# A change to a kernel

A Trainium2 kernel in Tile. Each change is traced through the code before it is run; then its result is given, and at the end why.

## The inputs

From the reference program:

~~~python
D_MODEL = 1024
BATCH = 1
SEQ = 256
DEPTH = 1
HEAD_DIM = 64
N_ATTN_HEADS = (D_MODEL // 2) // HEAD_DIM
ATTN_WIDTH = N_ATTN_HEADS * HEAD_DIM
MOBA_BLOCK = 256
MOBA_TOPK = 3
Q_CHUNK = 128
SGU_WIDTH = D_MODEL // 2
N_SGU_GROUPS = 8
SGU_GROUP_DIM = SGU_WIDTH // N_SGU_GROUPS
SGU_CHUNK = 128
D_FF = 4 * D_MODEL
N_MOD = 6
IN_WIDTH = 3 * ATTN_WIDTH + 2 * SGU_WIDTH + 2 * D_MODEL
EPS = 1e-6
_first_inputs = first_inputs
_narrow_inputs = first_inputs
DEPTH_2 = 2
GRID_W = 64
CTX_LEN = 256
MLA_HEADS = 8
Q_LORA = 256
KV_LORA = 128
QK_NOPE = 64
QK_ROPE = 32
V_HEAD = 64
QK_HEAD = QK_NOPE + QK_ROPE
ROPE_BASE = 10000.0
Q_BLOCK = 128
FNET_GROUPS = 4
FNET_GROUP_DIM = 64
FNET_C = FNET_GROUPS * FNET_GROUP_DIM
CONV_C = 256
CONV_W = 31
N_BRANCH = 3
PEER_HEADS = 8
N_KEYS = 128
N_EXPERTS = N_KEYS * N_KEYS
D_KEY = 128
PEER_TOPK = 16
PEER_CHUNK = 128
KV_IN = KV_LORA + QK_ROPE
REST_SPLITS = [Q_LORA, Q_LORA + FNET_C, Q_LORA + FNET_C + 2 * CONV_C]
def setup_inputs(seed=0):
    out = dict(first_inputs(seed))
    for name, value in second_inputs(seed + 1).items():
        if name != "x":
            out[name + "_2"] = value
    return out
def setup_inputs(seed=0):
    import zlib
    import numpy as np
    out = dict(_drawn_inputs(seed))
    spreads = {}
    factors = {'ctx_2': 8.0,
     'c_ctx_2': 8.0,
     'b_mod_2': 8.0,
     'g_norm1_2': 8.0,
     'g_ckv_2': 8.0,
     'w_ukv_2': 4.322,
     'g_cq_2': 8.0,
     'w_uq_2': 8.0,
     'g_qn_2': 8.0,
     'g_kn_2': 8.0,
     'b_dw_2': 8.0,
     'g_cln_2': 8.0,
     'b_cln_2': 8.0,
     'wb_attn_2': 4.219,
     'g_norm2_2': 8.0,
     'w_query_2': 3.843,
     'sub_keys_2': 3.848,
     'u_tab_2': 4.317,
     'v_tab_2': 3.868}
    for name, (base, spread) in spreads.items():
        noise = np.random.default_rng([zlib.crc32(name.encode()), seed]).standard_normal(out[name].shape)
        drawn = base * np.exp(spread * noise) if base else spread * noise
        out[name] = jnp.asarray(drawn.astype(out[name].dtype))
    for name, factor in factors.items():
        out[name] = (out[name] * factor).astype(out[name].dtype)
    return out
~~~

## The kernel

This version passes the check below. Parts that the changes do not touch are left out, as marked.

~~~python
import copy
from contextlib import contextmanager
import numpy as np
import concourse.bass as bass
import concourse.tile as tile
from concourse import mybir
F32 = mybir.dt.float32
FR = mybir.dt.float32r
BF = mybir.dt.bfloat16
I32 = mybir.dt.int32
U32 = mybir.dt.uint32
AF = mybir.ActivationFunctionType
OP = mybir.AluOpType
AX = mybir.AxisListType
PSUM = bass.MemoryType.PSUM
D = 1024
T = 256
EPS = 1e-6
NEG = -1.0e30
NPICK = 128
NCAND = 112
GATHER = (0,)
# ... lines 23 to 28 stand in the diff
DENSE = ((2, (2, 2, 1)), (2, (2, 2, 2)))
def _cols(v):
    v = np.asarray(v).reshape(-1, 128)
    return v.T
def _chunks(w, nk, cw):
    K, N = w.shape
    a = w.reshape(K // (128 * nk), nk, 128, N // cw, cw).transpose(3, 0, 2, 1, 4)
    return np.ascontiguousarray(a.reshape(N // cw, K // (128 * nk), 128, nk * cw))
def _dft():
    s = np.arange(256)
    ang = 2.0 * np.pi * ((s[:, None] * s[None, :]) % 256) / 256.0
    ct = np.cos(ang) / 16.0
    st = -np.sin(ang) / 16.0
    d = np.arange(64)
    a2 = 2.0 * np.pi * ((d[:, None] * d[None, :]) % 64) / 64.0
    bd = np.zeros((128, 256))
    for b in range(2):
        bd[b * 64:b * 64 + 64, b * 64:b * 64 + 64] = np.cos(a2) / 8.0
# ... lines 47 to 60 left out
def _consts():
# ... lines 62 to 64 left out
    mask = np.concatenate([m, np.zeros((128, 128)), m], 1)
    iota = np.broadcast_to(p[None, :], (128, 128))
    return np.ascontiguousarray(
        np.concatenate([ident, mask, iota, _dft(), _rope()], 1).astype(np.float32))
# ... lines 69 to 71 left out
def _layout(inp):
# ... lines 73 to 87 left out
    add("b_ada", _cols(f["b_ada"][0]))
# ... lines 89 to 93 left out
    for l in range(2):
        s = str(l)
        add("b_mod" + s, _cols(f["b_mod_2"][l]))
# ... lines 97 to 130 left out
        a["wb_fc" + s] = np.ascontiguousarray(np.concatenate(
            [_chunks(f["wb_fnet_2"][l], 2, 256), _chunks(f["wb_conv_2"][l], 2, 256)], 3))
        a["w_out" + s] = _chunks(f["w_out_2"][l], 4, 256)
        a["w_query" + s] = _chunks(f["w_query_2"][l], 4, 256)
        sk = f["sub_keys_2"][l]
        k = np.zeros((128, 8, 256), np.float32)
        for p in range(2):
            k[p * 64:p * 64 + 64, :, p * 128:p * 128 + 128] = sk[:, p].transpose(2, 0, 1)
        a["keys" + s] = np.ascontiguousarray(k.reshape(128, 2, 1024).transpose(1, 0, 2))
        u = f["u_tab_2"][l]
        if l in GATHER:
            a["u" + s] = u
        a["uT" + s] = np.ascontiguousarray(
            u.reshape(128, 128, 8, 128).transpose(0, 3, 2, 1).reshape(128, 128, 1024))
        a["v" + s] = f["v_tab_2"][l]
    return a
class Net:
    def __init__(self, nc, tc, A, wp, cst, pp):
# ... lines 149 to 155 stand in the diff
        self.rank, self.credit = 0, 0.0
        self.low, self.turn, self.ahead, self.hbufs = "V", 0, 0, 1
    def view(self, side):
        v = copy.copy(self)
        v.side = side
        return v
    def ranked(self, steps):
        if not self.rank:
            return next(steps, "end")
        with self.tc.high_priority(offset=self.rank):
            return next(steps, "end")
    def advance(self):
        got = self.ranked(self.steps)
        if isinstance(got, str):
            self.past.add(got)
        return got
    def between(self, work, side, word):
        while word not in side.past:
            got = side.advance()
            self.credit += SHARE[len(side.past) % 2][got is None]
            while self.credit >= 1.0:
                self.credit -= 1.0
                if self.ranked(work) == "end":
                    return
    def until(self, word):
        while word not in self.past:
            self.advance()
    def alongside(self, lead, side, rate):
        credit = 0.0
        while True:
# ... lines 186 to 190 left out
            credit += rate[min(len(side.past), len(rate) - 1)]
            while credit >= 1.0:
                credit -= 1.0
                side.advance()
    def alone(self, lead):
        while self.ranked(lead) != "end":
            pass
# ... lines 198 to 203 left out
    def tile(self, shape, dt=F32, tag=None, bufs=1):
        return self.sb.tile(shape, dt, name=tag, tag=tag, bufs=bufs)
    @contextmanager
    def scope(self, name):
        old = self.sb
        with self.tc.tile_pool(name=name, bufs=1, side=self.side, reuse_waits="tile") as p:
# ... lines 210 to 213 left out
    def psum(self, name):
        with self.tc.tile_pool(name=name, bufs=1, space=PSUM, reuse_waits="tile") as p:
            yield p
    def ps(self, shape=(128, 512), role="ps"):
        p, tag, n = self.roles.get(role, self.roles["ps"])
        return p.tile(list(shape), F32, name=tag, tag=tag, bufs=n)
# ... lines 220 to 224 left out
    def setup(self):
        nc, A = self.nc, self.A
        self.cols = self.cp.tile([128, A["cols"].shape[1]], F32, name="cols")
        self.cst = self.cp.tile([128, C_N], F32, name="cst")
        nrow = A["rows"].shape[0]
        self.rows = self.cp.tile([128, nrow], F32, name="rows")
        self.xT = self.cp.tile([128, 8, T], F32, name="xT")
        self.cT = self.cp.tile([128, 8, T], F32, name="cT")
# ... lines 233 to 240 left out
        for n in (1024, 256):
            t = self.cp.tile([128, 128], F32, name=f"ones{n}")
# ... lines 243 to 245 left out
        self.iota16b = self.cp.tile([128, 16, 16], BF, name="iota16b")
        nc.vector.tensor_copy(self.iota16b, self.bc(io[:, :16], 1, [128, 16, 16]))
        self.eye32 = self.cp.tile([128, 32, 32], BF, name="eye32")
# ... lines 249 to 251 left out
    def bc(ap, axis, shape):
        v = ap.rearrange("p (o a) -> p o a", o=1) if axis == 1 else ap.rearrange("p (a o) -> p a o", o=1)
        return v.to_broadcast(shape)
    def wload(self, ap, n=1024):
        t = self.wp.tile([128, 1024], F32, name="w", tag="w", bufs=3)
        self.nc.sync.dma_start(t[:, :n], ap)
        return t
    def wload_a(self, ap, n):
        if not self.ahead:
            return self.wload(ap, n)
        t = self.tile([128, 768], F32, tag="wa", bufs=2)
        self.nc.sync.dma_start(t[:, :n], ap)
        return t
    def wsplit(self, ap, n=1024, lo_eng=None):
        nc = self.nc
        w = self.wload(ap, n)
        hi = self.wp.tile([128, 1024], FR, name="wh", tag="wh", bufs=3)
        lo = self.wp.tile([128, 1024], FR, name="wl", tag="wl", bufs=3)
# ... lines 270 to 275 stand in the diff
        mm = self.nc.tensor.matmul
        mm(out, a[0], b[0], start=start, stop=False, skip_group_check=True)
        mm(out, a[0], b[1], start=False, stop=False, skip_group_check=True)
        mm(out, a[1], b[0], start=False, stop=stop, skip_group_check=True)
    def mm_feat(self, ps, ap, src, k0, nk, first, last, off=0, n=1024):
        hl = ap if isinstance(ap, tuple) else self.wsplit(ap, n)
        hv, lv = [z[:, off:off + nk * 256].rearrange("p (k c) -> p k c", k=nk) for z in hl]
        for j in range(2):
            s = slice(j * 128, j * 128 + 128)
            for k in range(nk):
                self.mm3(ps[:, j * 256:j * 256 + 256], (hv[:, k, s], lv[:, k, s]),
                         (src[0][:, k0 + k, :], src[1][:, k0 + k, :]), first and j == 0 and k == 0,
                         last and j == 1 and k == nk - 1)
    def proj_feat(self, w, src, nk):
        ps = self.ps()
        nb = w.shape[0]
        for b in range(nb):
            self.mm_feat(ps, w[b], src, b * nk, nk, b == 0, b == nb - 1)
            yield self.step
        return ps
    def proj_tok(self, w, hT):
        ps = self.ps()
        for b in range(2):
            hi, lo = self.wsplit(w[b])
            hv, lv = [z.rearrange("p (k c) -> p k c", k=4) for z in (hi, lo)]
            for tt in range(2):
                s = slice(tt * 128, tt * 128 + 128)
                for k in range(4):
                    self.mm3(ps[:, tt * 256:tt * 256 + 256], (hT[0][:, 4 * b + k, s], hT[1][:, 4 * b + k, s]),
                             (hv[:, k, :], lv[:, k, :]), b == 0 and tt == 0 and k == 0, b == 1 and tt == 1 and k == 3)
            yield self.step
        return ps
    def mods_start(self, name, cname, M):
        nc = self.nc
        ca = self.ca[cname] = self.cp.tile([128, 8, 32], F32, name="ca" + name)
        nc.vector.memset(ca, 0.0)
# ... lines 312 to 320 stand in the diff
                for i in range(2):
                    j = 2 * h + i
                    mul = nc.tensor.matmul(ps[32 * j:32 * j + 32, :], ca[:, k, :], t[h][:, i * 512:i * 512 + 512],
                                           start=(k == 0), stop=(k == 7), skip_group_check=True,
                                           tile_position=(0, 32 * j))
# ... lines 326 to 345 stand in the diff
        t = self.cp.tile([128, 8], F32, name="gs" + g)
        self.nc.vector.scalar_tensor_tensor(t, scale, 1.0, self.col(g, 0, 8), op0=OP.add, op1=OP.mult)
        return t
    def rsqrt(self, r, v, t):
        nc = self.nc
        nc.scalar.activation(t, v, AF.Sqrt)
        nc.vector.reciprocal(r, t)
        nc.vector.tensor_tensor(t, r, r, op=OP.mult)
        nc.vector.scalar_tensor_tensor(t, t, -0.5, v, op0=OP.mult, op1=OP.mult)
        nc.vector.scalar_tensor_tensor(r, t, 1.5, r, op0=OP.add, op1=OP.mult)
    def rstd_b(self, x, nk, n):
        nc = self.nc
        ps = self.ps((128, T))
        for i in range(nk // 2):
            sq = self.mt().rearrange("p (a b) -> p a b", a=2)
            nc.scalar.activation(sq, x[:, 2 * i:2 * i + 2, :], AF.Square)
            for j in range(2):
# ... lines 363 to 368 left out
    def split_tile(self, tag, nk, bufs=1):
        return (self.tile([128, nk, T], FR, tag=tag + "h", bufs=bufs),
                self.tile([128, nk, T], FR, tag=tag + "l", bufs=bufs))
    def norm_mod(self, x, gs, sh, out=None):
# ... lines 373 to 375 left out
        for k in range(8):
            t = self.tile([128, T], F32, tag="nt", bufs=self.dbl)
            nc.vector.scalar_tensor_tensor(t, x[:, k, :], gs[:, k:k + 1], r, op0=OP.mult, op1=OP.mult)
            nc.scalar.activation(hi[:, k, :], t, AF.Identity, bias=sh[:, k:k + 1])
# ... lines 380 to 382 left out
    def split_from(self, hi, lo, src):
        self.nc.scalar.activation(hi, src, AF.Copy)
        self.nc.vector.tensor_tensor(lo, src, hi.bitcast(F32), op=OP.subtract)
    def resid(self, x, ps, f, gate, xin=None):
# ... lines 387 to 395 left out
    def transpose_into(self, ps, src):
        n = src.shape[0]
        self.nc.tensor.transpose(ps, src, self.ident[:n, :n])
# ... lines 399 to 406 left out
    def block1_mix(self, x):
        nc, A = self.nc, self.A
        shift, scale = yield from self.mod("a", 0, 0)
        hT = self.norm_mod(x, self.gs(scale, "g_mix"), shift)
        W = A["w_in"]
        m32 = x
        v = self.tile([128, 2, 512], F32, tag="v1")
        uv = self.tile([128, 8, T], F32, tag="uvqk")
        u, vs = uv[:, 0:4, :], uv[:, 4:8, :].rearrange("p (t a) b -> p t (a b)", t=2)
        for c in range(2):
            ps = yield from self.proj_tok(W[8 + c], hT)
            nc.scalar.activation(vs[:, :, c * 256:c * 256 + 256], ps.rearrange("p (a b) -> p a b", a=2),
                                 AF.Gelu_apprx_tanh)
        for c in range(2):
            self.act_pair(u, c, (yield from self.proj_feat(W[6 + c], hT, 4)), AF.Gelu_apprx_tanh)
        yT = self.split_tile("o", 4)
        self.sgu(u, vs, yT)
        for c in range(2):
            ps = yield from self.proj_tok(W[4 + c], hT)
            nc.scalar.activation(v[:, :, c * 256:c * 256 + 256], ps.rearrange("p (a b) -> p a b", a=2), AF.Copy)
        for c in range(4):
            pg = yield from self.proj_feat(W[14 + c], hT, 4)
            sg = self.mt()
# ... lines 430 to 436 stand in the diff
        sig = self.tile([128, 8, T], F32, tag="sgsig")
# ... lines 438 to 446 stand in the diff
            pr = slice(2 * c, 2 * c + 2)
            ps = yield from self.proj_feat(A["w_pa"][c], oT, 4)
            t = self.mt()
            nc.vector.tensor_tensor(t, ps, self.flat(sig[:, pr, :]), op=OP.mult)
            nc.vector.tensor_tensor(t, t, self.flat(m32[:, pr, :]), op=OP.add)
            self.split_from(self.flat(m[0][:, pr, :]), self.flat(m[1][:, pr, :]), t)
        for c in range(4):
            self.resid(x, (yield from self.proj_feat(A["w_out"][c], m, 4)), c, gate, A["xT"])
    def block1_ffn(self):
        with self.scope("b1f"), self.psum("acc") as pool:
            yield from self._block1_ffn(self.xT, pool)
    def _block1_ffn(self, x, pool):
        nc, A = self.nc, self.A
        shift = (yield from self.mod("a", 1, 0))[1]
        scale, gate = yield from self.mod("a", 2, 0)
        hT = self.norm_mod(x, self.gs(scale, "g_ffn"), shift)
        acc = pool.tile([128, 8, T], F32, name="acc")
        ps = yield from self.proj_feat(A["w_ff1"][0], hT, 4)
        for i in range(16):
# ... lines 466 to 469 left out
            self.split_from(self.flat(hl[0]), self.flat(hl[1]), r)
            if i + 1 < 16:
                ps = yield from self.proj_feat(A["w_ff1"][i + 1], hT, 4)
            for j in range(2):
                hi, lo = self.wsplit(A["w_ff2"][2 * i + j])
                for d in range(8):
                    s = slice(d * 128, d * 128 + 128)
# ... lines 477 to 479 left out
        self.add_acc(x, acc, gate)
        r = self.rstd_b(x, 8, 1024)
        for k in range(8):
            nc.vector.scalar_tensor_tensor(x[:, k, :], x[:, k, :], self.col("g_final", k), r,
                                           op0=OP.mult, op1=OP.mult)
    def add_acc(self, x, acc, g):
        for d in range(8):
            self.nc.vector.scalar_tensor_tensor(x[:, d, :], acc[:, d, :], g[:, d:d + 1], x[:, d, :],
                                                op0=OP.mult, op1=OP.add)
    def softmax_rows(self, p, src, scale):
        nc = self.nc
        st = self.tile([128, 4], F32, tag="st", bufs=4)
        nc.vector.tensor_reduce(st[:, 0:1], src, axis=AX.X, op=OP.max)
        nc.vector.tensor_scalar(st[:, 1:2], st[:, 0:1], -scale, None, op0=OP.mult)
        nc.scalar.activation(p, src, AF.Exp, bias=st[:, 1:2], scale=scale, accum_out=st[:, 2:3])
        nc.vector.reciprocal(st[:, 3:4], st[:, 2:3])
        nc.vector.tensor_scalar(p, p, st[:, 3:4], None, op0=OP.mult)
# ... lines 497 to 529 stand in the diff
        k = st.shape[1]
        w = self.tile([128, 2, 16], F32, tag="rstw", bufs=2)
        self.nc.vector.tensor_scalar(w[:, 0, :k], st, 1.0 / n, EPS, op0=OP.mult, op1=OP.add)
        self.rsqrt(st, w[:, 0, :k], w[:, 1, :k])
    def sgu(self, u, vs, yT):
        nc, A = self.nc, self.A
        sg = self.tile([128, 8, T], F32, tag="sgsig")
        ws = self.flat(sg[:, 0:4, :]).rearrange("p (a b) -> p a b", a=8)
        nc.scalar.dma_start(ws.rearrange("p a b -> p (a b)"), A["w_sgu"])
        nc.gpsimd.affine_select(ws, ws, pattern=[[0, 8], [1, 128]], compare_op=OP.is_ge, fill=0.0, base=0,
                                channel_multiplier=-1)
        bs = self.flat(sg[:, 4:6, :]).rearrange("p (a b) -> p a b", a=4)
        b = A["b_sgu"]
        for e in range(2):
            nc.scalar.dma_start(bs[e * 64:e * 64 + 64], bass.AP(
                tensor=b.tensor, offset=b.offset + e * 128, ap=[[0, 64], [256, 4], [1, 128]]))
        gr = self.flat(sg[:, 6:8, :])
        g = A["g_sgu"]
# ... lines 548 to 555 left out
        for f in range(4):
            ps = self.ps((128, T))
            for e in range(2):
                g = 2 * f + e
                for tt in range(2):
                    nc.tensor.matmul(ps[e * 64:e * 64 + 64, tt * 128:tt * 128 + 128],
                                     vs[:, tt, g * 64:g * 64 + 64], ws[:, g, :], start=True, stop=True,
                                     skip_group_check=True)
# ... lines 564 to 567 left out
            self.split_from(yT[0][:, f, :], yT[1][:, f, :], z)
# ... lines 569 to 601 left out
    def latent(self, l, kps, qps):
# ... lines 603 to 620 left out
        for f in range(3 if qps is not None else 1):
            pt = self.ps((128, T), "pt")
            for tt in range(2):
                self.transpose_into(pt[:, tt * 128:tt * 128 + 128], cn[:, tt, f * 128:f * 128 + 128])
            g = self.col("g_ckv" + s) if f == 0 else self.col("g_cq" + s, f - 1)
            nc.vector.tensor_scalar(cT[:, f, :], pt, g, None, op0=OP.mult)
        return cT, cn, st
    def four_keys(self, l, lat, rope, hh, kT, v):
# ... lines 629 to 631 left out
        wk = self.wload_a(A["w_ukv" + s][hh, 0], 512)
        for tt in range(2):
# ... lines 634 to 641 left out
            ps = self.ps(role="sc")
# ... lines 643 to 645 left out
            nc.scalar.activation(v[:, tt], pv[:, :, 64:128], AF.Copy)
# ... lines 647 to 651 left out
    def four_queries(self, l, lat, rope, hh, qT):
# ... lines 653 to 655 left out
        wq = self.wload_a(A["w_uq" + s][hh, 0], 768)
        for tt in range(2):
# ... lines 658 to 660 left out
            ps = self.ps((128, 384), "sc")
# ... lines 662 to 673 left out
    def heads_T(self, src, dst, t0, g):
        pt = self.ps(role="pt")
        for h in range(4):
            self.transpose_into(pt[0:96, h * 128:h * 128 + 128], src[:, h, :])
        self.nc.vector.tensor_scalar(dst[0:96, :, t0:t0 + 128], pt[0:96].rearrange("p (h t) -> p h t", h=4), g,
                                     None, op0=OP.mult)
    def attend(self, qT, keys, oT, hh):
        nc = self.nc
        nk = 2 * len(keys)
        for p2 in range(2):
            hp = 2 * hh + p2
            po_t = self.ps((128, T), "po")
            for e in range(2):
                yield None
                h = 2 * p2 + e
                pT = self.tile([128, nk, T], F32, tag="cpq", bufs=self.cpqs)
                for qt in range(2):
                    ps = self.ps((128, nk * 128), "sc")
                    for i, (kT, _) in enumerate(keys):
                        nc.tensor.matmul(ps[:, i * 256:i * 256 + 256], qT[0:96, h, qt * 128:qt * 128 + 128],
                                         kT[0:96, h, :], start=True, stop=True, skip_group_check=True)
                    p = self.tile([128, nk * 128], F32, tag="prob", bufs=2)
                    self.softmax_rows(p, ps, 96.0 ** -0.5)
                    pt = self.ps((128, nk * 128), "pt")
                    for b in range(nk):
                        self.transpose_into(pt[:, b * 128:b * 128 + 128], p[:, b * 128:b * 128 + 128])
                    nc.scalar.activation(pT[:, :, qt * 128:qt * 128 + 128],
                                         pt.rearrange("p (b t) -> p b t", b=nk), AF.Copy)
                r = slice(e * 64, e * 64 + 64)
                for b in range(nk):
                    nc.tensor.matmul(po_t[r, :], keys[b // 2][1][:, b % 2, h, :], pT[:, b, :], start=(b == 0),
                                     stop=(b == nk - 1), skip_group_check=True)
            o = self.tile([128, T], F32, tag="ao")
            nc.scalar.activation(o, po_t, AF.Copy)
            self.split_from(oT[0][:, hp, :], oT[1][:, hp, :], o)
    def fourier(self, zf, fT):
# ... lines 710 to 713 left out
        for k in range(2):
# ... lines 715 to 718 left out
            nc.scalar.activation(self.flat(ab[k]), ps, AF.Copy)
        ps = self.ps()
        for k in range(2):
            n = 0
            for tt in range(2):
                for i in range(2):
                    nc.tensor.matmul(ps[:, k * 256:k * 256 + 256], ab[k][:, tt, i * 128:i * 128 + 128],
                                     ct[:, tt, i, :], start=(n == 0), stop=(n == 3), skip_group_check=True)
                    n += 1
        f32 = self.mt()
        nc.scalar.activation(f32, ps, AF.Copy)
        self.split_from(self.flat(fT[0]), self.flat(fT[1]), f32)
    def conv(self, l, up, acc, cvT):
# ... lines 732 to 747 left out
        for c in range(2):
            nc.vector.tensor_tensor(acc[:, c, :], acc[:, c, :], r, op=OP.mult)
            nc.scalar.activation(acc[:, c, :], acc[:, c, :], AF.Silu, bias=self.col("b_cln" + s, c),
                                 scale=self.col("g_cln" + s, c))
        self.split_from(cvT[0], cvT[1], acc)
    def keys_only(self, l, x, m, kc, vc):
        with self.scope("keys"):
            shift, scale = yield from self.mod(l, 0, m)
            hT = self.norm_mod(x, self.gs(scale, "g_norm1" + str(l)), shift)
            ps = yield from self.proj_tok(self.A["w_in" + str(l)][0], hT)
            cp = self.tile([128, 2, 256], F32, tag="cp1")
            self.nc.scalar.activation(self.flat(cp), ps, AF.Copy)
            lat = self.latent(l, cp, None)
            for hh in range(2):
                yield from self.four_keys(l, lat, None, hh, kc[:, 4 * hh:4 * hh + 4, :], vc[:, :, 4 * hh:4 * hh + 4, :])
# ... lines 763 to 765 left out
    def _mixer(self, l, x, m, given, own, xin):
        nc, A, s = self.nc, self.A, str(l)
        shift, scale = yield from self.mod(l, 0, m)
        hT = self.norm_mod(x, self.gs(scale, "g_norm1" + s), shift)
        W = A["w_in" + s]
        cp = self.tile([128, 2, 2, 256], F32, tag="cpq", bufs=self.cpqs)
        for i in range(2):
            ps = yield from self.proj_tok(W[i], hT)
            nc.scalar.activation(self.flat(cp[:, i]), ps, AF.Copy)
        rope = self.rope_tables(l) if own else None
        if self.ahead:
            zf, cacc = self.tile([128, 2, T], F32, tag="zf"), self.tile([128, 2, T], F32, tag="cacc")
        else:
            zq = self.tile([128, 4, T], F32, tag="q4")
            zf, cacc = zq[:, 0:2, :], zq[:, 2:4, :]
        up = self.tile([128, 2, T + 30], F32, tag="up")
        nc.vector.memset(up, 0.0)
        ca, sg = self.mt(), self.mt()
        nc.scalar.activation(ca, (yield from self.proj_feat(W[3], hT, 4)), AF.Copy)
        nc.scalar.activation(sg, (yield from self.proj_feat(W[4], hT, 4)), AF.Sigmoid)
        nc.vector.tensor_tensor(up[:, :, 15:15 + T], ca.rearrange("p (a b) -> p a b", a=2),
                                sg.rearrange("p (a b) -> p a b", a=2), op=OP.mult)
        nc.scalar.activation(self.flat(zf), (yield from self.proj_feat(W[2], hT, 4)), AF.Copy)
        lat = self.latent(l, cp[:, 0], cp[:, 1])
        sig = self.tile([128, 8, T], F32, tag="sig")
        m32 = x if xin is not None else self.tile([128, 8, T], F32, tag="m32")
        oT = self.split_tile("o", 4)
# ... lines 793 to 800 stand in the diff
                    kx = self.tile([128, 4, T], F32, tag="k4", bufs=self.hbufs)
                    vx = self.tile([128, 2, 4, 64], F32, tag="v4", bufs=self.hbufs)
                    keys = [(kc[:, hs, :], vc[:, :, hs, :]), (kx, vx)]
                else:
                    keys = [(kc[:, hs, :], vc[:, :, hs, :])]
                yield from self.four_keys(l, lat, rope, hh, *keys[-1])
                yield from self.four_queries(l, lat, rope, hh, qT)
                yield from self.attend(qT, keys, oT, hh)
        def branches():
            for c in range(4):
                self.act_pair(sig, c, (yield from self.proj_feat(W[5 + c], hT, 4)), AF.Sigmoid)
            for g in range(2):
                bT = self.split_tile("fc", 2)
                if g == 0:
                    self.fourier(zf, bT)
                else:
                    yield from self.conv(l, up, cacc, bT)
                for c in range(4):
                    sg = self.mt()
                    nc.scalar.activation(sg, (yield from self.proj_feat(W[9 + 4 * g + c], hT, 4)), AF.Sigmoid)
                    ps = self.ps()
                    self.mm_feat(ps, A["wb_fc" + s][c, 0][:, g * 512:g * 512 + 512], bT, 0, 2, True, True, n=512)
                    mv = self.flat(m32[:, 2 * c:2 * c + 2, :])
                    if g == 0:
                        nc.vector.tensor_tensor(mv, ps, sg, op=OP.mult)
                    else:
                        nc.vector.tensor_tensor(sg, ps, sg, op=OP.mult)
                        nc.vector.tensor_tensor(mv, mv, sg, op=OP.add)
                    yield self.step
# ... lines 830 to 836 stand in the diff
        mT = self.split_tile("h", 8)
        for c in range(4):
            pr = slice(2 * c, 2 * c + 2)
            ps = yield from self.proj_feat(A["wb_attn" + s][c], oT, 4)
            t = self.mt()
            nc.vector.tensor_tensor(t, ps, self.flat(sig[:, pr, :]), op=OP.mult)
            nc.vector.tensor_tensor(t, t, self.flat(m32[:, pr, :]), op=OP.add)
            self.split_from(self.flat(mT[0][:, pr, :]), self.flat(mT[1][:, pr, :]), t)
        for c in range(4):
            self.resid(x, (yield from self.proj_feat(A["w_out" + s][c], mT, 4)), c, gate, xin)
    def top16(self, a, vals, idx, clobber=True):
        nc = self.nc
        nc.vector.max(vals[:, 0:8], a)
        nc.vector.max_index(idx[:, 0:8], vals[:, 0:8], a)
        b = a if clobber else self.tile([128, 128], F32, tag="t16", bufs=2)[:, :a.shape[1]]
        nc.vector.match_replace(b, vals[:, 0:8], a, -3.0e38)
        nc.vector.max(vals[:, 8:16], b)
        nc.vector.max_index(idx[:, 8:16], vals[:, 8:16], b)
    def route(self, l, hT, outs):
        nc, A, s = self.nc, self.A, str(l)
        q = self.tile([128, 8, T], F32, tag="q")
        for c in range(4):
            self.act_pair(q, c, (yield from self.proj_feat(A["w_query" + s][c], hT, 4)), AF.Copy)
# ... lines 860 to 866 left out
        for tt in range(2):
            v16 = self.tile([128, 8, 2, 16], F32, tag="v16")
            i16 = self.tile([128, 8, 2, 16], U32, tag="i16")
            for hp in range(4):
                yield None
                ps = self.ps()
                for e in range(2):
                    h = 2 * hp + e
                    nc.tensor.matmul(ps[:, e * 256:e * 256 + 256], q[:, h, tt * 128:tt * 128 + 128],
                                     keys[h // 4][:, h % 4, :], start=True, stop=True, skip_group_check=True)
                sc = self.mt().rearrange("p (a b) -> p a b", a=4)
                nc.scalar.activation(self.flat(sc), ps, AF.Copy)
                for e in range(2):
                    yield None
                    for p in range(2):
                        self.top16(sc[:, 2 * e + p, :], v16[:, 2 * hp + e, p, :], i16[:, 2 * hp + e, p, :])
# ... lines 883 to 930 left out
    def gather_route(self, l, x, m):
# ... lines 932 to 936 left out
        with self.scope("route"):
            routes = self.routes(keep)
            shift = (yield from self.mod(l, 1, m))[1]
            scale = (yield from self.mod(l, 2, m))[0]
            hT = self.norm_mod(x, self.gs(scale, "g_norm2" + s), shift)
            for tt in range(2):
                for f in range(2):
                    ps = self.ps()
                    for k in range(4):
                        for i in range(2):
                            nc.tensor.matmul(ps[:, k * 128:k * 128 + 128],
                                             hT[i][:, 4 * f + k, tt * 128:tt * 128 + 128].bitcast(F32),
                                             self.ident, start=(i == 0), stop=(i == 1), skip_group_check=True)
                    nc.scalar.activation(ht[tt][:, f * 512:f * 512 + 512], ps, AF.Copy)
# ... lines 951 to 967 left out
    def gather(self, s, x, gcol, picks):
        nc, A = self.nc, self.A
        for tt in range(2):
            eidi, eidT, ht, gate = picks[tt]
            sc = self.tile([128, 128], F32, tag="sdot")
            for k in range(128):
                ut, _ = self.fetch(A["u" + s], eidi[:, k:k + 1])
                j = self.tile([128, 512], F32, tag="gz", bufs=2).bitcast(BF)
                nc.vector.scalar_tensor_tensor(j, ut, 1.0, ht, op0=OP.mult, op1=OP.mult,
                                               accum_out=sc[:, k:k + 1])
                yield None
            act = self.tile([128, 128], F32, tag="act")
            nc.scalar.activation(act, sc, AF.Gelu_apprx_tanh)
# ... lines 981 to 985 left out
            for q in range(2):
                ga = self.ps()
                for b in range(4):
# ... lines 989 to 993 left out
                    for m in range(8):
# ... lines 995 to 1000 left out
                        for e in range(2):
                            for n in range(2):
                                c = 64 * n + 32 * e
                                mul = nc.tensor.matmul(ga[c:c + 32, :], Z[:, e, m, :],
                                                       vt[e][0][:, n * 512:n * 512 + 512], start=(mm == 0),
                                                       stop=(mm == 31), skip_group_check=True, tile_position=(0, c))
# ... lines 1007 to 1010 left out
                nc.scalar.activation(g, ga, AF.Copy)
# ... lines 1012 to 1020 left out
    def peer_dense(self, l, x, m, ahead, units):
        nc, A, s = self.nc, self.A, str(l)
        with self.scope("peerd"):
# ... lines 1024 to 1026 left out
            shift = (yield from self.mod(l, 1, m))[1]
            scale, gcol = yield from self.mod(l, 2, m)
            with self.scope("early") as early:
                pre = [early.tile([128, 16, T], F32, name="G", tag="G", bufs=units[0]) for _ in range(ahead)]
                with self.scope("route") as rp:
# ... lines 1032 to 1036 left out
                    for tt in range(2):
                        ts = slice(tt * 128, tt * 128 + 128)
                        i12, gate = routes[tt]
                        pt = self.ps((128, 384))
                        for p in range(2):
                            self.transpose_into(pt[:, p * 128:p * 128 + 128], i12[:, p, :])
                        self.transpose_into(pt[:, 256:384], gate.rearrange("p h k -> p (h k)"))
                        for p in range(2):
                            nc.vector.tensor_copy(iT[:, p, ts], pt[:, p * 128:p * 128 + 128])
                        nc.vector.tensor_copy(gT[:, ts], pt[:, 256:384])
# ... lines 1047 to 1052 left out
    def dense(self, s, hT, iT, gp, pre, pools, units, x, gcol):
# ... lines 1054 to 1068 left out
        def gate_rows(q, t0, n):
# ... lines 1070 to 1072 left out
            isl = slice(q * NI, q * NI + NI)
            for u in range(t0, t0 + n, TG):
                ps = self.ps(role="pt")
                for v in range(u, u + TG, TB):
# ... lines 1077 to 1079 left out
                    ts = slice(v, v + TB)
# ... lines 1081 to 1085 left out
                    for j in range(TB):
                        o = (v - u + j) * NI
                        for i in range(3):
                            nc.tensor.matmul(ps[:, o:o + NI], ohB[:, :, j], A3[:, i, :, j], start=(i == 0),
                                             stop=(i == 2), skip_group_check=True)
                pv = ps.rearrange("p (t h i) -> p h i t", h=2, i=16)
                for h in range(2):
                    nc.scalar.activation(G[2 * q + h][:, :, u:u + TG], pv[:, h], AF.Copy)
        def scores(j, a, role):
            ps = self.ps(role=role)
            for e in range(2):
                hi, lo = self.wsplit(A["uT" + s][2 * j + e])
                for k in range(8):
                    ks = slice(k * 128, k * 128 + 128)
# ... lines 1100 to 1103 left out
        def weights(j, a):
# ... lines 1105 to 1108 left out
            self.split_from(wh, wl, a)
            return wh, wl
        def outputs(j, wh, wl):
            for e in range(2):
                i = 2 * j + e
                hi, lo = self.wsplit(A["v" + s][i * 128:i * 128 + 128, :], lo_eng=nc.gpsimd)
                es = slice(e * 256, e * 256 + 256)
                for d in range(8):
                    ds = slice(d * 128, d * 128 + 128)
# ... lines 1118 to 1125 left out
        with self.psum("pre") as pool:
            self.roles["pre"] = (pool, "pre", 2)
# ... lines 1128 to 1135 left out
        with self.psum("acc") as pool:
            acc = pool.tile([128, 8, T], F32, name="acc")
            yield from score_of(0)
            for j in range(NP):
                w = weights(j, A2[j])
                yield from score_of(j + 1)
                yield from outputs(j, *w)
                for q in range(1, 4):
                    n = 16 * q - start[q]
                    if start[q] <= j < 16 * q:
                        gate_rows(q, (j - start[q]) * (T // n), T // n)
            self.add_acc(x, acc, gcol)
    def dump(self, name, t):
        if "dbg_" + name in self.A:
            self.nc.sync.dma_start(self.A["dbg_" + name], t.rearrange("p a b -> p (a b)"))
    def context(self, pool, kc, vc):
        self.rank = RANK[2]
        self.roles = {"ps": (pool, "psc", 2), "pt": (pool, "ptc", 1), "po": (pool, "poc", 1)}
        yield from self.mixer(0, self.cT, 1, lambda: (kc, vc), False, self.A["cT"])
        yield "mixed"
        self.dump("c1", self.cT)
        self.roles = {"ps": (self.pp, "gacc", 1)}
        with self.scope("peer"):
            picks = yield from self.gather_route(0, self.cT, 1)
            yield "routed"
            self.rank = 0
            gcol = (yield from self.mod(0, 2, 1))[1]
            with self.scope("gather"):
                yield from self.gather("0", self.cT, gcol, picks)
        self.dump("c2", self.cT)
        with self.scope("kv1") as p:
            self.vc1 = p.tile([128, 2, 8, 64], F32, name="vc1")
            yield from self.keys_only(1, self.cT, 1, self.cT, self.vc1)
            yield "keys"
    def run(self):
# ... lines 1171 to 1176 stand in the diff
        with self.scope("kv0") as kp:
            kc, vc = kp.tile([128, 8, T], F32, name="kc0"), kp.tile([128, 2, 8, 64], F32, name="vc0")
# ... lines 1179 to 1184 stand in the diff
                self.between(work, c, "routed")
# ... lines 1186 to 1191 stand in the diff
            self.dump("x0", self.xT)
            with self.psum("pa") as pool:
                self.roles.update(sc=(pool, "sc", 2), pt=(pool, "ptx", 1), po=(pool, "po", 1))
                self.ahead, self.mts, self.hbufs, self.dbl = MIX[0]
                self.low = LOW[2]
                self.alongside(self.mixer(0, self.xT, 0, lambda: (kc, vc), True), c, PACE[2])
            self.dump("x1", self.xT)
        self.low = LOW[3]
        self.mts, self.dbl = 4, 2
        self.roles = main
        self.alongside(self.peer_dense(0, self.xT, 0, *DENSE[0]), c, PACE[3])
        self.dump("x2", self.xT)
        self.roles = dict(main)
        with self.psum("pa") as pool:
# ... lines 1206 to 1211 stand in the diff
            self.alongside(self.mixer(1, self.xT, 0, given, True), c, PACE[4])
        self.dump("x3", self.xT)
        c.until("end")
        self.roles = main
        self.low = LOW[5]
        self.alone(self.peer_dense(1, self.xT, 0, *DENSE[1]))
        with self.scope("out"):
            self.store()
    def store(self):
        nc, A = self.nc, self.A
        for tt in range(2):
            o = self.tile([128, 1024], F32, tag="out", bufs=2)
            for f in range(2):
                ps = self.ps()
                for k in range(4):
                    self.transpose_into(ps[:, k * 128:k * 128 + 128],
                                        self.xT[:, 4 * f + k, tt * 128:tt * 128 + 128])
                nc.scalar.activation(o[:, f * 512:f * 512 + 512], ps, AF.Copy)
            nc.sync.dma_start(A["out"][tt * 128:tt * 128 + 128, :], o)
def build(nc, tc, A):
    with tc.tile_pool(name="cst", bufs=1) as cst, tc.tile_pool(name="wp", bufs=1) as wp, \
            tc.tile_pool(name="pp", bufs=1, space=PSUM) as pp:
        Net(nc, tc, A, wp, cst, pp).run()
# ... lines 1235 to 1250 left out
~~~

## The check

Each version is built for the chip and then run in the instruction-level simulator with its race detector on. The run must end, and the outputs must be finite and agree with the reference within bounds. A version can fail by a data race, a semaphore race, a deadlock, NaN or inf, wrong values, a read of memory that it has not written, or a refusal by the build. The simulator fills memory that was never written with NaN and refuses most reads of bytes that still belong to an earlier tile. Tile gives a tile its slot at its first write; tiles of one tag take their slots in the order in which the code first writes them, while other ready work may be reordered; a deadlock over slots is found when the kernel is built.

## Change 1, to the kernel above

~~~diff
--- before.py
+++ after.py
@@ -23,6 +23,7 @@
 PACE = ((1, 1, 1), (1, 2, 1.4), (1, 1, 1.0), (1, 1.3, 1.0), (1, 1, 0.8))
 LOW = (("P", "V"), "VP", "V", "V", "VP", "V")
 MIX = ((1, 2, 1, 1), (0, 4, 1, 2))
+MODS = (0.4, 0.1, 0.3)
 RANK = (0, 0, 0)
 SHARE = ((0.3, 1.0), (0.5, 1.2))
 MTS = (3, 2)
@@ -149,7 +150,7 @@
         self.nc, self.tc, self.A = nc, tc, A
         self.wp, self.cp, self.pp, self.sb = wp, cst, pp, None
         self.side = "left"
-        self.roles = {"ps": (pp, "ps", 2), "pt": (pp, "pg", 1), "po": (pp, "gacc", 1)}
+        self.roles = {"ps": (pp, "ps", 2), "pt": (pp, "pg", 1), "po": (pp, "ps", 2), "mods": (pp, "gacc", 1)}
         self.step, self.mark, self.mts = None, None, 4
         self.M, self.ca, self.cpqs = {}, {}, 1
         self.steps, self.past, self.dbl = None, set(), 2
@@ -270,6 +271,11 @@
         self.step = nc.scalar.activation(hi[:, :n], w[:, :n], AF.Copy)
         self.turn += 1
         eng = lo_eng or (nc.gpsimd if self.low[self.turn % len(self.low)] == "P" else nc.vector)
+        bg = self.ahead_mods
+        bg["credit"] += bg["rate"]
+        while bg["credit"] >= 1.0:
+            bg["credit"] -= 1.0
+            next(bg["steps"], None)
         eng.tensor_tensor(lo[:, :n], w[:, :n], hi[:, :n].bitcast(F32), op=OP.subtract)
         return hi, lo
     def mm3(self, out, a, b, start, stop):
@@ -312,9 +318,9 @@
         nc.scalar.activation(ca[:, :, 0:M], self.col(cname, 0, 8 * M).rearrange("p (k m) -> p k m", m=M), AF.Silu)
     def mods(self, w, bias, ca, M, g):
         nc = self.nc
-        out = self.M[bias, g] = self.cp.tile([128, M, 16], F32, name=f"mod_{bias}{g}")
+        out = self.cp.tile([128, M, 16], F32, name=f"mod_{bias}{g}")
         bp = COLS[bias][0]
-        ps = self.ps()
+        ps = self.ps(role="mods")
         for k in range(8):
             t = [self.wload(w[k, :, 2 * g + h, :]) for h in range(2)]
             for h in (1, 0):
@@ -326,20 +332,24 @@
             yield None
         r = self.wp.tile([128, 1024], F32, name="w", tag="w", bufs=3)[:, 0:512]
         nc.scalar.activation(r, ps, AF.Copy)
-        p2 = self.ps()
+        p2 = self.ps(role="mods")
         for b in range(4):
             nc.tensor.transpose(p2[:, b * 128:b * 128 + 128], r[:, b * 128:b * 128 + 128], self.ident)
         pv = p2.rearrange("p (b j m) -> p j b m", b=4, j=4)
         bv = self.cols[:, bp + g * 16:bp + g * 16 + 16].rearrange("p (j b) -> p j b", j=4)
         for m in range(M):
             nc.vector.tensor_tensor(out[:, m, :].rearrange("p (j b) -> p j b", j=4), pv[:, :, :, m], bv, op=OP.add)
-    def mod(self, l, g, m):
-        key = ("b_ada" if l == "a" else f"b_mod{l}", g)
-        if key not in self.M:
+        self.M[bias, g] = out
+    def vectors(self):
+        for l, g in ((0, 0), ("a", 0), (0, 1), (0, 2), ("a", 1), ("a", 2), (1, 0), (1, 1), (1, 2)):
             if l == "a":
                 yield from self.mods(self.A["w_ada"], "b_ada", self.ca["c"], 1, g)
             else:
                 yield from self.mods(self.A[f"w_mod{l}"], f"b_mod{l}", self.ca["c2"], 2, g)
+    def mod(self, l, g, m):
+        key = ("b_ada" if l == "a" else f"b_mod{l}", g)
+        while key not in self.M:
+            yield next(self.ahead_mods["steps"])
         v = self.M[key][:, m, :]
         return v[:, 0:8], v[:, 8:16]
     def gs(self, scale, g):
@@ -430,7 +440,6 @@
             nc.scalar.activation(sg, pg, AF.Sigmoid)
             ps = yield from self.proj_feat(A["w_ps"][c], yT, 4)
             nc.vector.tensor_tensor(self.flat(m32[:, 2 * c:2 * c + 2, :]), ps, sg, op=OP.mult)
-        yield from self.mod("a", 1, 0)
         qk = self.tile([128, 8, T], F32, tag="uvqk")
         for c in (0, 2, 1, 3):
             self.act_pair(qk, c, (yield from self.proj_feat(W[c], hT, 4)), AF.Copy)
@@ -438,9 +447,7 @@
         for c in range(4):
             self.act_pair(sig, c, (yield from self.proj_feat(W[10 + c], hT, 4)), AF.Sigmoid)
         oT = self.split_tile("o", 4)
-        yield from self.mod("a", 2, 0)
         yield from self.attn1(qk, v, oT)
-        yield from self.mod(1, 0, 0)
         gate = (yield from self.mod("a", 1, 0))[0]
         m = self.split_tile("h", 8)
         for c in range(4):
@@ -497,33 +504,37 @@
     def attn1(self, qk, v, oT):
         nc = self.nc
         mask = self.cst[:, C_MASK:C_MASK + 384]
-        for hp in range(4):
-            po_t = self.ps((128, T), "po")
-            for e in range(2):
-                yield None
-                h = 2 * hp + e
-                r = slice(e * 64, e * 64 + 64)
-                q, k = qk[r, hp, :], qk[r, 4 + hp, :]
-                ps = self.ps((128, 384), "sc")
-                nc.tensor.matmul(ps[:, 0:128], q[:, 0:128], k[:, 0:128], start=True, stop=True)
-                nc.tensor.matmul(ps[:, 128:384], q[:, 128:256], k, start=True, stop=True)
-                s = self.tile([128, 384], F32, tag="prob", bufs=2)
-                nc.vector.scalar_tensor_tensor(s, ps, 0.125, mask, op0=OP.mult, op1=OP.add)
-                self.softmax_rows(s[:, 0:128], s[:, 0:128], 1.0)
-                self.softmax_rows(s[:, 128:384], s[:, 128:384], 1.0)
-                pt = self.ps((128, 384), "pt")
-                for b in range(3):
-                    self.transpose_into(pt[:, b * 128:b * 128 + 128], s[:, b * 128:b * 128 + 128])
-                pT = self.tile([128, 384], F32, tag="probT")
-                nc.scalar.activation(pT, pt, AF.Copy)
-                vc = slice(h * 64, h * 64 + 64)
-                nc.tensor.matmul(po_t[r, :], v[:, 0, vc], pT[:, 0:256], start=True, stop=False,
-                                 skip_group_check=True)
-                nc.tensor.matmul(po_t[r, 128:256], v[:, 1, vc], pT[:, 256:384], start=False, stop=True,
-                                 skip_group_check=True)
-            o = self.tile([128, T], F32, tag="ao")
-            nc.scalar.activation(o, po_t, AF.Copy)
-            self.split_from(oT[0][:, hp, :], oT[1][:, hp, :], o)
+        def probs(h):
+            r = slice(h % 2 * 64, h % 2 * 64 + 64)
+            q, k = qk[r, h // 2, :], qk[r, 4 + h // 2, :]
+            ps = self.ps((128, 384), "sc")
+            nc.tensor.matmul(ps[:, 0:128], q[:, 0:128], k[:, 0:128], start=True, stop=True)
+            nc.tensor.matmul(ps[:, 128:384], q[:, 128:256], k, start=True, stop=True)
+            s = self.tile([128, 384], F32, tag="prob", bufs=2)
+            nc.vector.scalar_tensor_tensor(s, ps, 0.125, mask, op0=OP.mult, op1=OP.add)
+            self.softmax_rows(s[:, 0:128], s[:, 0:128], 1.0)
+            self.softmax_rows(s[:, 128:384], s[:, 128:384], 1.0)
+            return s
+        s = probs(0)
+        for h in range(8):
+            yield None
+            nxt = probs(h + 1) if h < 7 else None
+            if h % 2 == 0:
+                po = self.ps((128, T), "po")
+            pt = self.ps((128, 384), "pt")
+            for b in range(3):
+                self.transpose_into(pt[:, b * 128:b * 128 + 128], s[:, b * 128:b * 128 + 128])
+            pT = self.tile([128, 384], F32, tag="probT")
+            nc.scalar.activation(pT, pt, AF.Copy)
+            vc, r = slice(h * 64, h * 64 + 64), slice(h % 2 * 64, h % 2 * 64 + 64)
+            nc.tensor.matmul(po[r, :], v[:, 0, vc], pT[:, 0:256], start=True, stop=False, skip_group_check=True)
+            nc.tensor.matmul(po[r, 128:256], v[:, 1, vc], pT[:, 256:384], start=False, stop=True,
+                             skip_group_check=True)
+            if h % 2 == 1:
+                o = self.tile([128, T], F32, tag="ao")
+                nc.scalar.activation(o, po, AF.Copy)
+                self.split_from(oT[0][:, h // 2, :], oT[1][:, h // 2, :], o)
+            s = nxt
     def tok_stats(self, src, st, i, n):
         self.nc.scalar.activation(self.mt()[:, :n], src, AF.Square, accum_out=st[:, i:i + 1])
     def rstd_of(self, st, n):
@@ -793,8 +804,6 @@
         def attention():
             kc, vc = given()
             for hh in range(2):
-                if hh == 1 and not self.ahead:
-                    yield from self.mod(l, 2, m)
                 hs = slice(4 * hh, 4 * hh + 4)
                 qT = self.tile([128, 4, T], F32, tag="q4", bufs=self.hbufs)
                 if own:
@@ -830,7 +839,6 @@
         if self.ahead:
             yield from attention()
         yield from branches()
-        yield from self.mod(l, 1, m)
         if not self.ahead:
             yield from attention()
         gate = (yield from self.mod(l, 1, m))[0]
@@ -1171,6 +1179,7 @@
         self.setup()
         self.mods_start("2", "c2", 2)
         self.mods_start("1", "c", 1)
+        self.ahead_mods = {"steps": self.vectors(), "credit": 0.0, "rate": 0.0}
         c = self.view("right")
         c.mts, c.dbl = 3, 1
         main = dict(self.roles)
@@ -1179,6 +1188,7 @@
             with self.psum("pc") as pool:
                 c.steps = c.context(pool, kc, vc)
                 self.alone(c.mod(0, 0, 1))
+                self.ahead_mods["rate"] = MODS[0]
                 self.low, c.low = LOW[0]
                 self.mts, c.mts = MTS
                 work = self.block1()
@@ -1186,6 +1196,8 @@
                 self.alongside(work, c, PACE[0])
                 c.until("mixed")
             self.low, self.mts = LOW[1], 4
+            self.alone(self.mod("a", 2, 0))
+            self.ahead_mods["rate"] = MODS[1]
             work = self.block1_ffn()
             self.between(work, c, "routed")
             self.alongside(work, c, PACE[1])
@@ -1206,6 +1218,8 @@
             self.roles.update(sc=(pool, "sc", 2), pt=(pool, "ptx", 1), po=(pool, "po", 1))
             self.ahead, self.mts, self.hbufs, self.dbl = MIX[1]
             self.low = LOW[4]
+            self.alone(self.mod(1, 0, 0))
+            self.ahead_mods["rate"] = MODS[2]
             def given():
                 c.until("keys")
                 return self.cT, c.vc1
~~~

### Trace

1. Hunks in order.
   - Adds `MODS`, three rates.
   - Main roles: `po` moves to tag `ps` (2 slots) and `mods` takes `gacc` (1 slot, pool `pp`).
   - `wsplit` may step the shared generator between the `hi` and `lo` writes.
   - `mods` uses role `mods` for both PSUM tiles, and `self.M[...]` is set only at the end.
   - `vectors()` lists nine groups; `mod` pulls from it until its key exists.
   - Explicit `mod` calls are dropped from block 1 and the mixer.
   - `attn1` is pipelined: `probs(h+1)` is issued before the tail of head h.
   - `run` creates `ahead_mods`, forces some groups complete and sets rates 0.4, 0.1 and 0.3.

2. Can the generator re-enter itself, or be missing? `mods` calls `wload`, which never calls `wsplit`, so `next(bg["steps"])` does not nest. `self.ahead_mods` is assigned before `c = self.view("right")`, and `copy.copy` shares the dict and `self.M`. The printed lines of `mods_start` call no `wsplit`. This closes.

3. Are all keys produced? The keys requested are `b_mod0`, `b_mod1` and `b_ada`, each with g 0..2. The `vectors` tuple holds exactly those nine. `out` is written by the four transposes' evacuation before `self.M[bias, g] = out`. No read precedes its writer.

4. Does `attn1` fit the two `ps` slots? Roles of main in block 1 have no printed `sc`, so it falls back to `ps`; lines 1186 to 1191 are partly unseen.
   - h=0: `probs(0)` takes slot A and frees it once `s` is written; `probs(1)` takes B; `po` takes A.
   - h=1: `probs(2)` takes B, freed by its `scalar_tensor_tensor`; `po` is copied to `o` and A is freed.
   - h=7: no next head, `po` drains.
   - `prob` has two buffers for `s` and `nxt`; `probT` has one, freed by the two matmuls before the next copy.
   - The second `po` matmul accumulates on columns 128:256 whose bits the first one set. The `start` of e=1 is on partitions 64..127, other quadrants. Correct.

5. Does the insertion inside `wsplit` exhaust tag `w` (3 slots)? The split's `w` is live until `lo`; a mods step loads two more, which makes three. At a group end, `r` takes another `w`, then the next group loads two. `r` is freed by the transposes into `p2`, and `lo` needs only `w`, `hi` and a `wl` slot. PSUM slots aside, each blocked load waits only for work that can proceed. By itself it drains.

6. Where does the generator stand between calls? `yield None` sits inside `for k in range(8)`. On the step after k=7, `mods` copies `ps`, fills `p2`, sets `M`, and `vectors` goes directly into the next group: it takes a new `ps` from `gacc` and writes k=0 before yielding. So at every pause before exhaustion one `gacc` tile is open, already written, with its release still ahead in the code. Nine groups make 72 steps.

7. Who else uses `gacc`? `context` keeps, after "mixed", `self.roles = {"ps": (self.pp, "gacc", 1)}`: the same pool, tag and single slot. Formerly main's `po` user had finished by then. Now main's `mods` tile is live in that slot. Does it drain first?

8. State at that point. `run` does `c.until("mixed")`, then `self.alone(self.mod("a", 2, 0))`, so six groups are complete. By step 6 the seventh, (1, 0), is open. Could the rate 0.4 have exhausted the list already? Block 1 has 18 `w_in` chunks of two blocks plus `w_ps`, `w_pa` and `w_out`, about 52 splits; the context mixer about 54. That is about 42 steps on top of 9, near 51 of 72: inside (1, 0), around k=2 or 3. Not exhausted, and nothing completes it before the next phase.

9. The next phase sets the rate to 0.1 and runs `self.between(work, c, "routed")`. First c advance: `gather_route` runs `norm_mod`, then four `ps = self.ps()` tiles of transposes, all with role `ps`, so all `gacc`. Tiles of a tag are first written in code order, so these wait for the release of the (1, 0) tile. That release needs the remaining k steps and the copy to `r`, with rate 0.1 about ten splits per step, so some fifty splits away in code.

10. Could that only be a delay? Follow the shared tags. `route` runs four `proj_feat` on `w_query`, two splits each, into `gacc`. Their matmuls cannot start, since each `ps` there stands behind the blocked tiles. Each c split keeps its `wh` and `wl` slot (3 each) until its matmuls run. `between` gives main 0.5 step per such c step (`SHARE[1][0]`), so c makes eight splits against about four by main.
    - Splits 1 to about 5 in code include three by c: these hold all three `wh` slots.
    - The next splits load `w`, but their `hi` has no slot, so three `w` tiles stay held.
    - Every later `w` load, in code order, waits, including the two `w` loads of each remaining mods step.
    At 0.1 per split, at most one mods step is placed among these first eight or so splits, against several needed.

11. The cycle: mods matmuls of (1, 0) wait for `w`; `w` waits for `wh`; `wh` waits for the w_query matmuls; these wait for `gacc`; `gacc` waits for the last mods matmul and copy. Reordering of ready work does not help, because none of these is ready and same-tag order is fixed. Could a different start index avoid it? If (1, 0) ended within the first splits, (1, 1) would open `gacc` in the same call, and c's later `gacc` tiles would wait in the same way. So the exact count of step 8 does not decide it.

12. Remaining places, briefly. PSUM banks in block 1: `ps` 2, `pg` 1, `gacc` 1 and `pc` 4 make eight, unchanged; the FFN's `acc` is 8 × 256 × 4 = 8 KiB, four banks, beside `pp`'s four. The mods transposes and vector adds keep legal operands. The gather's `ga` accumulators, held over yields in the same `gacc`, would meet the same contention.

13. Weighing: no value or race fault is met in the printed lines. The `gacc` slot held open by a half-done modulation group, while the context stream needs it and the shared weight slots fill, closes a wait cycle that the build should find on any schedule. Forecast: deadlock over slots.

Verdict before the run: it deadlocks (chance of passing: 6 in 100).

### Result

The version deadlocked.

~~~text
DeadlockException: Deadlock detected!
Tile gacc_4281 (needed by I-4306, InstMatmult from kernel.py::283) is waiting for a slot of tag 'gacc' (without tag= or offset=, a tile's tag is its name) of pool 'pp' (bufs=1); all of that tag's slots are held by gacc_4296.
Tile w_4469 (needed by I-4470, InstDMACopy from kernel.py::258) is waiting for a slot of tag 'w' (without tag= or offset=, a tile's tag is its name) of pool 'wp' (bufs=3); all of that tag's slots are held by w_4432, w_4462, w_4467.
Tile wh_4434 (needed by I-4436, InstActivation from kernel.py::271) is waiting for a slot of tag 'wh' (without tag= or offset=, a tile's tag is its name) of pool 'wp' (bufs=3); all of that tag's slots are held by wh_4284, wh_4364, wh_4404.
If the tiles on a line above must be live at the same time, raise bufs= for their tag or give some of them another tag.
  line 1261, in kernel: with _tile.TileContext(nc, schedule_with_timeline_sim=True) as tc:
~~~

## Trying a fix

Steps 7 and 11 found it: `gacc_4296`, a mods tile opened inside a context `wsplit`, blocks that projection's `gacc_4281`; `wh_4434` and `w_4469` wait behind. Mods need a slot of their own: `pg`, if `attn1` transposes into `ps` and the generator ends before `gate_rows` needs `pg`.

~~~diff
--- before.py
+++ after.py
@@ -151,5 +151,5 @@
         self.wp, self.cp, self.pp, self.sb = wp, cst, pp, None
         self.side = "left"
-        self.roles = {"ps": (pp, "ps", 2), "pt": (pp, "pg", 1), "po": (pp, "ps", 2), "mods": (pp, "gacc", 1)}
+        self.roles = {"ps": (pp, "ps", 2), "pt": (pp, "pg", 1), "po": (pp, "ps", 2), "mods": (pp, "pg", 1)}
         self.step, self.mark, self.mts = None, None, 4
         self.M, self.ca, self.cpqs = {}, {}, 1
@@ -1184,4 +1184,5 @@
         c.mts, c.dbl = 3, 1
         main = dict(self.roles)
+        self.roles["pt"] = (self.pp, "ps", 2)
         with self.scope("kv0") as kp:
             kc, vc = kp.tile([128, 8, T], F32, name="kc0"), kp.tile([128, 2, 8, 64], F32, name="vc0")
@@ -1212,4 +1213,5 @@
         self.mts, self.dbl = 4, 2
         self.roles = main
+        self.alone(self.ahead_mods["steps"])
         self.alongside(self.peer_dense(0, self.xT, 0, *DENSE[0]), c, PACE[3])
         self.dump("x2", self.xT)
~~~

Until `peer_dense`, only mods tiles use `pg`, and only the context stream uses `gacc`. In `attn1` the open `po` takes one `ps` slot while `sc` and `pt` pass through the other in turn. The bank count is unchanged. One split's `w` and two mods loads fill all three `w` slots, so a further `w` tile held in a left-out line of `route` or `gather` would deadlock. That is the main risk, and passing is more likely than not. Chance of passing: 77 in 100.

The patched version passed the check.

The run confirms the three hunks together, none of them alone; the patched version was not run on a chip. The patch cures the fault. It gives up background modulation during and after the first `peer_dense`, so `MODS[2]` has nothing left to pace, and `attn1` loses a separate slot for its transposes. Sending `gate_rows` to tag `ps` is another place, untried. "Only mods tiles use `pg`" leaves the left-out lines of `setup` unchecked. "Would deadlock" is too strong: a further held `w` tile closes a cycle only where its release waits for the blocked split or mods load. The left-out lines of `route` and `gather` are not shown, so only the run answers for them.

## Why change 1 failed

A slot goes to a tile at its first write and frees only after that tile's last use, as the message and the stated slot rule have it. `proj_feat` makes its tile before `wsplit` runs, so a generator stepped there can write first.

In the earlier passing kernel `mods` used the role `ps` of whichever stream called it, outside `wsplit`, and the `gacc` tile of `attn1` needed no weight load.

On a chip. The build stops while the instructions are being ordered, so no program exists and nothing reaches a chip.

The trace in hindsight. Steps 6, 7 and 11 decided it: an open modulation tile, a slot shared with the context stream, and the wait chain that the message prints.

Step 9, "The next phase sets the rate to 0.1", misplaces the event: block 1 already runs `self.between(work, c, "routed")` at `MODS[0]`, 0.4.

Step 10, "at most one mods step", is false: `gacc_4296` and the pair `w_4467`, `w_4469` belong to at least two, too close in ids for ten splits each.

Step 8's "inside (1, 0)" was an estimate for the end of block 1, later than the event; the message names no group. Its "six groups are complete" rests on `self.alone(self.mod("a", 2, 0))`, which also runs only after block 1, and step 11 takes over the name (1, 0) without support. The cycle does not depend on which group is open.

Step 4's "lines 1186 to 1191 are partly unseen" is false: the diff prints all six, and none of them changes the roles.

Step 9 blames the transposes; the reported waiter is an `mm3` matmul.

Step 7's "had finished by then" has no line behind it.

Step 12's doubt about `ga` does not arise in the patched version, where `mods` uses `pg` from the start.

To carry over. When a background generator is stepped inside a shared helper, check whether its tiles can hold every slot of a tag that a caller still has to write, whether they were opened before the caller made its tile or between that and its first write. Then check whether finishing the background tile needs anything that the blocked caller holds, here the weight slots of its splits.
